# A change to a kernel

A Trainium2 kernel in raw Bass. Each change is traced through the code before it is run; then its result is given, and at the end why.

## The inputs

From the reference program:

~~~python
D_MODEL = 1024
BATCH = 1
SEQ = 256
DEPTH = 2
N_MIXERS = 2
N_POOL_LAYERS = (DEPTH + 1) // 2
N_ATTN_LAYERS = DEPTH // 2
POOL_WINDOWS = (2, 4, 8, 16)
N_POOL_GROUPS = len(POOL_WINDOWS)
POOL_GROUP_DIM = D_MODEL // N_POOL_GROUPS
HEAD_DIM = 64
N_Q_HEADS = D_MODEL // HEAD_DIM
N_KV_HEADS = 4
GQA_GROUP = N_Q_HEADS // N_KV_HEADS
WINDOW = 128
BLOCK = 128
ROPE_THETA = 500000.0
ROT_DIM = HEAD_DIM // 4
D_FF = 2816
LN_EPS = 1e-5
DEEPNORM_ALPHA = (2 * DEPTH) ** 0.25
DEEPNORM_BETA = (8 * DEPTH) ** -0.25
NEG_INF = -1e30
kernel_name = "hybrid_pool_swa_sink_macaron_deepnorm"
_drawn_inputs = setup_inputs
def setup_inputs(seed: int = 0) -> dict:
    key = jax.random.key(seed)
    ks = jax.random.split(key, 16)
    f32 = jnp.float32
    D, F = D_MODEL, D_FF
    QKV = (N_Q_HEADS + 2 * N_KV_HEADS) * HEAD_DIM
    x = jax.random.normal(ks[0], (BATCH, SEQ, D), f32)
    offs = jax.random.randint(ks[1], (BATCH, 1), 0, 1024, dtype=jnp.int32)
    positions = jnp.arange(SEQ, dtype=jnp.int32)[None, :] + offs
    ln_g = 1.0 + 0.02 * jax.random.normal(ks[2], (DEPTH, 3, D), f32)
    ln_b = 0.02 * jax.random.normal(ks[3], (DEPTH, 3, D), f32)
    ffn_w_gate = jax.random.normal(ks[4], (DEPTH, 2, D, F), f32) * D ** -0.5
    ffn_w_up = jax.random.normal(ks[5], (DEPTH, 2, D, F), f32) * D ** -0.5
    ffn_w_down = jax.random.normal(ks[6], (DEPTH, 2, F, D), f32) * (F ** -0.5 * DEEPNORM_BETA)
    pool_w = jax.random.normal(ks[7], (N_POOL_LAYERS, N_POOL_GROUPS, POOL_GROUP_DIM, POOL_GROUP_DIM), f32) * (POOL_GROUP_DIM ** -0.5 * DEEPNORM_BETA)
    pool_b = 0.01 * jax.random.normal(ks[8], (N_POOL_LAYERS, D), f32)
    pool_scale = 1.0 + 0.1 * jax.random.normal(ks[9], (N_POOL_LAYERS, D), f32)
    attn_w_qkv = jax.random.normal(ks[10], (N_ATTN_LAYERS, D, QKV), f32) * D ** -0.5
    attn_b_qkv = 0.01 * jax.random.normal(ks[11], (N_ATTN_LAYERS, QKV), f32)
    attn_sinks = 0.5 * jax.random.normal(ks[12], (N_ATTN_LAYERS, N_Q_HEADS), f32)
    attn_w_o = jax.random.normal(ks[13], (N_ATTN_LAYERS, N_Q_HEADS * HEAD_DIM, D), f32) * ((N_Q_HEADS * HEAD_DIM) ** -0.5 * DEEPNORM_BETA)
    attn_b_o = 0.01 * jax.random.normal(ks[14], (N_ATTN_LAYERS, D), f32)
    return {"x": x, "positions": positions, "ln_g": ln_g, "ln_b": ln_b,
            "ffn_w_gate": ffn_w_gate, "ffn_w_up": ffn_w_up, "ffn_w_down": ffn_w_down,
            "pool_w": pool_w, "pool_b": pool_b, "pool_scale": pool_scale,
            "attn_w_qkv": attn_w_qkv, "attn_b_qkv": attn_b_qkv, "attn_sinks": attn_sinks,
            "attn_w_o": attn_w_o, "attn_b_o": attn_b_o}
def setup_inputs(seed=0):
    import zlib
    import numpy as np
    out = dict(_drawn_inputs(seed))
    spreads = {}
    factors = {'pool_b': 8.0, 'attn_b_qkv': 8.0, 'attn_sinks': 8.0, 'attn_b_o': 8.0}
    for name, (base, spread) in spreads.items():
        noise = np.random.default_rng([zlib.crc32(name.encode()), seed]).standard_normal(out[name].shape)
        drawn = base * np.exp(spread * noise) if base else spread * noise
        out[name] = __import__('jax').numpy.asarray(drawn.astype(out[name].dtype))
    for name, factor in factors.items():
        out[name] = (out[name] * factor).astype(out[name].dtype)
    return out
~~~

## The kernel

This version passes the check below. Parts that the changes do not touch are left out, as marked.

~~~python
import math
from contextlib import ExitStack
import numpy as np
import concourse.bass as bass
from concourse import mybir
P = 128
D = 1024
S = 256
F = 2816
KT = D // P
TT = S // P
UNITS = F // P
FFNS = 4
HD = 64
NQ = 16
NKV = 4
ROT = 16
HALF = ROT // 2
THETA = 500000.0
WINDOWS = (2, 4, 8, 16)
GC = D // len(WINDOWS)
ALPHA = 4.0 ** 0.25
EPS = 1e-5
SCALE = HD ** -0.5
NEG = -1e30
LAST = 3
QKV_UNITS = 6
POOL_UNITS = 2
WO_UNITS = 8
RAW_UNITS = 1
FIRST = 2
WIDE = UNITS - 3
G0 = [0, UNITS, 2 * UNITS, 3 * UNITS + QKV_UNITS]
D0 = [0, UNITS + POOL_UNITS, 2 * UNITS + POOL_UNITS, 3 * UNITS + POOL_UNITS + WO_UNITS]
G_QKV = 3 * UNITS
D_POOL = UNITS
D_WO = 3 * UNITS + POOL_UNITS
X0 = [g - RAW_UNITS for g in G0]
X_QKV = G_QKV - RAW_UNITS
EXTRA = 2
G_SLOTS = 3
D_SLOTS = 4
T_EVENT = {1: 1, 2: 2, 3: 3, 4: 4}
SQUARED = {1: 1, 2: 1, 3: 1, 4: 1, 5: 0}
FFN_NORM = [0, 2, 3, 5]
FFN_EVENT = [0, 1, 2, 4]
QKV_EVENT = 3
def trunk_kernel(nc, x, positions, ln_g, ln_b, w_gate, w_up, w_down, pool_w, pool_b, pool_scale,
# ... lines 49 to 52 left out
    ALU = mybir.AluOpType
    ACT = mybir.ActivationFunctionType
    AX = mybir.AxisListType
    with ExitStack() as ctx:
        def sb(name, shape, dt=f32):
            return ctx.enter_context(nc.sbuf_tensor(name, shape, dt))
        def sem(name):
            return ctx.enter_context(nc.semaphore(name))
# ... lines 61 to 67 left out
        xT_hi, xT_lo = xT[:, :, 0, :], xT[:, :, 1, :]
# ... lines 69 to 105 left out
        ps = ctx.enter_context(nc.psum_tensor("ps", [P, 8, 512], f32))
        ACC = [[ps[:, 2 * t + h, :] for h in range(2)] for t in range(TT)]
        WORK = 4
# ... lines 109 to 170 left out
        pT_ps = sem("pT_ps")
        pT_a = sem("pT_a")
        pT_v = sem("pT_v")
        oT_ps = sem("oT_ps")
        oT_hi_done = sem("oT_hi_done")
        oT_lo_done = sem("oT_lo_done")
        y_done = sem("y_done")
        out_done = sem("out_done")
        WO_AT = ((), (), (2, 3), (), (4, 5), (6,), (7,), ())
        K_PARTS, K_HALVES = ((0, 2), (2, 4), (4, 8)), ((0, 4), (4, 8))
        K_UP = ((0, 4), (4, 6), (6, 8))
        TASKS = [(g, n) for g in range(NKV) for n in range(TT)]
        def ln_scale(n):
            return aux[:, 0:D] if n == 1 else gb[:, 0, :]
        def ln_offset(n):
            return kx[:, 0:D] if n == 1 else aux[:, 0:D] if n == 4 else gb[:, 1, :]
        def square_count(n):
            return sum(m <= n for m in SQUARED)
        def d_count(E):
            return E - (POOL_UNITS if E > D_POOL else 0)
        def pool_raw(j):
            return raw_d[:, (D_POOL // 2) % 2, j, :]
        def after(eng, s, value):
            if not isinstance(value, int) or value > 0:
                eng.wait_ge(s, value)
        def raw_unit(G, half):
            c = raw_g[:, (G // 2) % 2, half, :].rearrange("p (k f) -> p k f", k=KT)
            return c[:, :, (G % 2) * P:(G % 2 + 1) * P]
        def raw_qkv(G, half):
            return raw_g[:, (G // 2) % 2, G % 2, half * 1024:(half + 1) * 1024].rearrange("p (k f) -> p k f", k=KT)
        def g_slot(f, u):
            if f is None:
                return (0, EXTRA, 1, 0, 1, 0)[u]
            if f > 0 and u == 1:
                return EXTRA
            return (u == 0) * (f > 1) if f > 0 and u < 2 else (u - 1) % 2 if f == 1 else u % 2
        def next_splits(f, u, it):
            if 1 <= u < UNITS - 2:
                return [(f, u + 2, it)]
            if f in (1, 2) and u == UNITS - 2:
                return [next_first(f, 0)]
            return []
        def next_first(f, u):
            return (f + 1 if f != 2 else None, u)
        def hT_bank():
            return ACC[0][0].rearrange("p (u s) -> p u s", u=2)
        def tokens_bank(t):
            return ps[:, WORK + 2 + t, :].rearrange("p (u m f) -> p u m f", u=2, m=2)
        def g_half(buf, slot, half):
            return buf[:, slot, half * 1024:(half + 1) * 1024].rearrange("p (k f) -> p k f", k=KT)
        def direct(f, u):
            return u in (0, UNITS - 1) or f > 0 and u == 1
        def split_unit(f, u):
            return (X_QKV + u, G_QKV + u, raw_qkv) if f is None else (X0[f] + u, G0[f] + u, raw_unit)
        def unit_bank(u, m):
            return ps[:, WORK + 2 * (u % 2) + m, :]
        def x_bank(e, t, q):
            return ps[:, WORK + 2 * t + q, :] if e == QKV_EVENT else ACC[t][q]
# ... lines 229 to 233 left out
        def _(sp):
# ... lines 235 to 240 left out
            def load_gate_up(f, c, it=0):
                C = G0[f] // 2 + c
                if f == 0 and c == 2:
                    sp.wait_ge(g_used, RAW_UNITS)
                if f > 0 or c >= 2:
                    sp.wait_ge(g_lo_done, 2 * (X0[f] + 2 * c - 2) + 8 * it)
                dst = raw_g[:, C % 2, :, :].rearrange("p m (k f) -> p m k f", k=KT)
                for m, w in enumerate((gate_v, up_v)):
                    sp.dma_start(dst[:, m], w[f, :, :, bass.ds(2 * P * c + 4 * P * it, 2 * P)]).then_inc(g_in[C % 2], 16)
            def load_down(f, c, it=0):
                E = D0[f] // 2 + c
                after(sp, d_lo_done, d_count(2 * (E - 1)) + 4 * it)
                if E == D_POOL // 2 + 2:
                    sp.wait_ge(acc_done, 8)
                for m in range(2):
                    sp.dma_start(raw_d[:, E % 2, m, :], down_v[f, :, bass.ds(2 * c + m + 4 * it, 1), :].rearrange("p a d -> p (a d)")).then_inc(d_in[E % 2], 16)
            def load_d(E, srcs):
                after(sp, d_lo_done, d_count(2 * (E - 1)))
                for m, src in enumerate(srcs):
                    dst = raw_d[:, E % 2, m, :]
                    sp.dma_start(dst.rearrange("p (g d) -> p g d", g=4) if len(src.shape) == 3 else dst, src).then_inc(d_in[E % 2], 16)
            def load_first(m, k0, k1, s):
                dst = raw_g[:, 0, m, :].rearrange("p (k f) -> p k f", k=KT)
                sp.dma_start(dst[:, k0:k1, :], (gate_v, up_v)[m][0, :, k0:k1, 0:2 * P]).then_inc(s, 16)
# ... lines 265 to 278 left out
            for f in range(FFNS):
# ... lines 280 to 292 left out
                if f == 2:
                    for i, j in enumerate((2, 0, 1)):
                        C = G_QKV // 2 + i
# ... lines 296 to 311 left out
        def _(gp):
# ... lines 313 to 320 left out
            def load_scale(n):
                gp.dma_start(ln_scale(n), ln_g[n // 3, n % 3:n % 3 + 1, :].to_broadcast([P, D])).then_inc(scale_in, 16)
            def load_offset(n):
                gp.dma_start(ln_offset(n), ln_b[n // 3, n % 3:n % 3 + 1, :].to_broadcast([P, D])).then_inc(offset_in, 16)
            def low_half(f, u, half):
                X, G, src = split_unit(f, u)
                gp.wait_ge(g_hi_done, 2 * X + half + 1)
                gp.wait_ge(g_lo_done, 2 * X + half)
                gp.tensor_tensor(g_half(g_lo, g_slot(f, u), half), src(G, half), g_half(g_hi, g_slot(f, u), half).bitcast(f32),
                                 ALU.subtract).then_inc(g_lo_done, 1)
            def attention_pool():
                gp.dma_start(gb[:, 0, :], b_o[0:1, :].to_broadcast([P, D])).then_inc(b_o_in, 16)
                sink(0)
                sink(1)
                gp.wait_ge(res_done, 2)
                load_scale(4)
                for i in range(2, len(TASKS)):
                    if i == 4:
                        gp.wait_ge(qkv_sb, 6)
                        load_offset(4)
                    sink(i)
                low_half(3, 1, 1)
            def sink(i):
                g = TASKS[i][0]
                if i == 0:
                    gp.wait_ge(small_in, 32)
                    gp.wait_ge(h_lo_done, 3 * UNITS)
                elif i > 1:
                    gp.wait_ge(e_done, i - 1)
                gp.tensor_copy(sc[i % 2][:, :, P].rearrange("p (e a) -> p e a", e=2),
                               sinkb[:, 4 * g:4 * g + 4].rearrange("p (a e) -> p e a", e=2)).then_inc(sink_in, 1)
# ... lines 352 to 376 left out
                    gp.dma_start(aux[:, 0:1536], b_qkv[0:1, :].to_broadcast([P, 1536])).then_inc(aux_in, 16)
                elif n == 4:
                    attention_pool()
                for t in range(TT):
                    if n == 0:
                        if t == 1:
                            gp.wait_ge(xn_done, 2)
                        low_half(1, 1, t)
                    elif t == 0 and n in (2, 3):
                        low_half(*next_first(n - 1, 1), 1)
                    gp.wait_ge(stat_done, 2 * n + t + 1)
                    gp.tensor_tensor(rstd[:, t, 1:2], rstd[:, t, 0:1], mhalf[:, :], ALU.pow).then_inc(rstd_done, 1)
        def attention_act(act, g_split, d_split):
            def wo_split(k):
                d_split(D_WO + k)
            def duplicate(t):
                act.wait_ge(qkv_sb, t + 1)
                act.activation(kd[:, t, :, 1, :], kd[:, t, :, 0, :], ACT.Copy).then_inc(dup_done, 1)
            def transposed(c, t):
                act.wait_ge(qkT_ps, 2 * c + t + 1)
                bank = ps[:, (2 if c == 2 else WORK + 2) + t, :].rearrange("p (a s) -> p a s", a=4)
                if c == 0:
                    act.activation(kT[:, :, t * P:(t + 1) * P], bank, ACT.Copy).then_inc(qkT_done, 1)
                else:
                    act.activation(qT[:, 4 * c - 4:4 * c, t * P:(t + 1) * P], bank, ACT.Copy, scale=SCALE).then_inc(qkT_done, 1)
            def diag(i):
                g, n = TASKS[i]
                if n == 1:
                    act.wait_ge(s_done, i + 1)
                    after(act, pT_ps, i - 1)
                    act.activation(sc[i % 2][:, :, 0:P], two_banks[:, :, P:2 * P], ACT.Copy).then_inc(diag_done, 1)
            def exps(i):
                act.wait_ge(m_done, i + 1)
                for h in range(4):
                    ins = act.activation(sc[i % 2][:, h, :], sc[i % 2][:, h, :], ACT.Exp, bias=sm[:, i % 2, 1, h:h + 1],
                                         accum_out=sm[:, i % 2, 3, h:h + 1])
                ins.then_inc(e_done, 1)
            def pT_copy(i):
                if TASKS[i][1] == 0:
                    act.wait_ge(pT_ps, i + 1)
                    act.activation(pT0[:, :, :], ps[:, WORK + 2, :].rearrange("p (h q) -> p h q", h=4), ACT.Copy).then_inc(pT_a, 1)
            def o_hi(i):
                g, n = TASKS[i]
                act.wait_ge(oT_ps, i + 1)
                act.activation(xT_hi[:, 2 * g:2 * g + 2, n * P:(n + 1) * P], ps[:, WORK + 3, 0:2 * P].rearrange("p (a q) -> p a q", a=2),
                               ACT.Copy).then_inc(oT_hi_done, 1)
            g_split(None, 2)
            duplicate(0)
            g_split(None, 3)
            duplicate(1)
            wo_split(0)
            wo_split(1)
            g_split(None, 4)
            transposed(0, 0)
            transposed(0, 1)
            transposed(1, 0)
            g_split(None, 5)
            act.activation(sm[:, 0, 5, 0:1], mhalf[:, :], ACT.Exp)
            transposed(1, 1)
            exps(0)
            diag(1)
            for i in range(len(TASKS)):
                if i >= 1:
                    o_hi(i - 1)
                if i in (0, 2, 6):
                    pT_copy(i)
                if i == 2:
                    transposed(2, 1)
                if i + 1 < len(TASKS):
                    exps(i + 1)
                if i == 4:
                    pT_copy(i)
                if i + 2 < len(TASKS):
                    diag(i + 2)
                if i == 1:
# ... lines 452 to 456 left out
            g_split(3, 1)
            o_hi(len(TASKS) - 1)
            act.activation(sm[:, 0, 5, 0:1], mhalf[:, :], ACT.Silu)
        @block.scalar
        def _(act):
            def g_split(f, u, it=0, halves=(0, 1)):
                X, G, src = split_unit(f, u)
                if halves[0] == 0:
                    if f == 0 and u == 1:
                        for s in gate_in[0:3]:
                            act.wait_ge(s, 16)
                    elif f == 0 and u == 2:
                        act.wait_ge(gate_in[3], 16)
                    else:
                        act.wait_ge(g_in[(G // 2) % 2], 32 * (G // 4 + 1) + 32 * it)
                    if f is None:
                        after(act, g_used, G_QKV + (-1, -2, 0, 1, 3, 4)[u])
                    elif f == 0:
                        after(act, g_used, 0 if u < 3 else G - 1 + 4 * it)
                    else:
                        after(act, g_used, G0[f] + ((-1, -2, 0, 2) if f == 2 else (-1, 0, 0, 2))[u] if u < 4 else G - 1 + 4 * it)
                for half in halves:
                    if f == 0 and u in (1, 2) and half == 1:
                        if u == 1:
                            act.wait_ge(up_low_in, 16)
                        act.wait_ge(g_in[u - 1], 32)
                    act.activation(g_half(g_hi, g_slot(f, u), half), src(G, half), ACT.Copy).then_inc(g_hi_done, 1)
            def d_split(E, it=0):
                if E == 0:
                    act.wait_ge(unit0_in[0], 16)
                else:
                    act.wait_ge(d_in[(E // 2) % 2], 32 * (E // 4 + 1) + 32 * it)
                after(act, d_used, E - D_SLOTS + 1 + 4 * it)
                act.activation(d_hi[:, E % D_SLOTS, :], raw_d[:, (E // 2) % 2, E % 2, :], ACT.Copy).then_inc(d_hi_done, 1)
            def silu_of(f, u, it=0):
                if direct(f, u):
                    act.wait_ge(g_used, G0[f] + u + 1)
                    gate = unit_bank(u, 0)[:, 0:S]
                else:
                    act.wait_ge(gu_done, WIDE * f + u + 4 * it)
                    gate = gu[:, u % 2, 0, :]
                act.activation(gu[:, u % 2, 0, :], gate, ACT.Silu).then_inc(silu_done, 1)
            def low_of(f, u, it=0):
                act.wait_ge(g_used, G0[f] + u + 1 + 4 * it)
                both = ps[:, WORK + 2 * (u % 2):WORK + 2 * (u % 2) + 2, :]
                act.activation(gu[:, u % 2, :, :], both[:, :, S:2 * S], ACT.Copy).then_inc(low_done, 1)
            def h_hi_of(f, u, it=0):
                act.wait_ge(hf_done, UNITS * f + u + 1 + 4 * it)
                act.activation(hT_hi[:, (D0[f] + u) % D_SLOTS, :], hf[:, u % 2, :], ACT.Copy).then_inc(h_hi_done, 1)
            def unit(f, u, it=0):
                ahead = next_splits(f, u, it)
# ... lines 508 to 533 left out
            def silu_tokens(f, t):
                act.wait_ge(*((tokens_done, f) if t == 0 else (g_used, G0[f] + 2)))
                act.activation(gu[:, t, 0, :].rearrange("p (u f) -> p u f", u=2), tokens_bank(t)[:, :, 0, :], ACT.Silu).then_inc(silu_done, 1)
            def first_units(f):
                d_split(D0[f])
                d_split(D0[f] + 1)
                silu_tokens(f, 1)
                g_split(f, 3, halves=(0,))
                act.wait_ge(hT_ps, 2 * f)
                slot = D0[f] % D_SLOTS
                act.activation(hT_hi[:, slot:slot + 2, :], hT_bank(), ACT.Copy).then_inc(h_hi_done, 2)
                g_split(f, 3, halves=(1,))
                d_split(D0[f] + 2)
            def squares(n):
                t = SQUARED[n]
                act.wait_ge(mean_done, square_count(n))
                act.activation(squares_out, xn[:, t, :], ACT.Square, bias=mv[:, t, 1:2], scale=1.0 / 32,
                               accum_out=rstd[:, t, 0:1]).then_inc(var_done, 1)
            def channel_major(e, between=None):
                if e == 0:
                    for t in range(TT):
                        act.wait_ge(tr_done, 2 * t + 2)
                        act.activation(xf[:, t, 4:8, :], x_bank(0, t, 1).rearrange("p (k s) -> p k s", k=4), ACT.Copy).then_inc(xf_up_done, 1)
                for t in range(TT):
                    for q in range(2):
# ... lines 559 to 561 left out
                        act.activation(xT_hi[:, 4 * q:4 * q + 4, t * P:(t + 1) * P], x_bank(e, t, q).rearrange("p (k s) -> p k s", k=4),
                                       ACT.Copy).then_inc(x_hi_done, 1)
                    if t == 0 and between:
                        between()
            def enter(f):
                def between():
                    g_split(f, FIRST, halves=(0,))
                    squares(FFN_EVENT[f])
                    g_split(f, FIRST, halves=(1,))
                channel_major(FFN_EVENT[f], between)
                silu_tokens(f, 0)
# ... lines 573 to 576 left out
            for f in range(FFNS):
# ... lines 578 to 593 left out
                if f == 0:
                    act.wait_ge(d_scaled, POOL_UNITS)
                    for t in range(TT):
                        for c in range(2):
                            act.wait_ge(u_done, 2 * t + c + 1)
                            act.activation(uT[t][:, 4 * c:4 * c + 4, :], ps[:, WORK + 2 * t + c, :].rearrange("p (k s) -> p k s", k=4),
                                           ACT.Copy).then_inc(u_sb, 1)
                    enter(1)
                if f == 1:
# ... lines 603 to 609 left out
        def rotary_tables(dve, link):
# ... lines 611 to 618 left out
            A = [ang[:, i] for i in range(8)]
# ... lines 620 to 637 left out
        def attention_dve(dve, link, g_split, d_split, residual_bias):
            def rotate(v, tmp_a, tmp_b, heads, t):
                cos, sin, nsin = (rot[:, t, c, :].rearrange("p (a j) -> p a j", a=1).to_broadcast([P, heads, HALF]) for c in range(3))
                lo, hi = v[:, :, 0:HALF], v[:, :, HALF:ROT]
                dve.tensor_tensor(tmp_a[:, :, 0:HALF], lo, cos, ALU.mult)
                dve.tensor_tensor(tmp_a[:, :, HALF:ROT], hi, cos, ALU.mult)
                dve.tensor_tensor(tmp_b[:, :, 0:HALF], hi, nsin, ALU.mult)
                link(dve.tensor_tensor(tmp_b[:, :, HALF:ROT], lo, sin, ALU.mult))
                return dve.tensor_tensor(v[:, :, 0:ROT], tmp_a, tmp_b, ALU.add)
            def chunk(c, t):
# ... lines 648 to 654 left out
                else:
                    lo = 512 * (c - 1)
                    flat, heads = q_sb[:, t, :], 8
                    v = flat.rearrange("p (h d) -> p h d", h=8)
                    if c == 2:
                        dve.wait_ge(qkT_ps, 2 + t + 1)
                    link(dve.tensor_tensor(flat, src, aux[:, lo:lo + 512], ALU.add))
                after(dve, qkv_sb, 2 * c + t)
                tmp = rtmp[:, :, 0:heads, :]
                rotate(v, tmp[:, 0], tmp[:, 1], heads, t).then_inc(qkv_sb, 1)
            def scores(i):
                g, n = TASKS[i]
                s = sc[i % 2]
                if n == 0:
                    dve.wait_ge(s_done, i + 1)
                    after(dve, pT_ps, i - 1)
                    ins = dve.tensor_tensor(s[:, :, 0:P], two_banks[:, :, 0:P], cst[:, 1:2, :].to_broadcast([P, 4, P]), ALU.add)
                else:
                    dve.wait_ge(diag_done, g + 1)
                    ins = dve.copy_predicated(s[:, :, 0:P], cst[:, 2:3, :].bitcast(i32).to_broadcast([P, 4, P]), two_banks[:, :, 0:P])
                ins.then_inc(s_sb, 1)
            def maxima(i):
                s = sc[i % 2]
                dve.wait_ge(s_sb, i + 1)
                dve.wait_ge(sink_in, i + 1)
                dve.tensor_reduce(sm[:, i % 2, 1, :], s[:, :, :], axis=AX.X, op=ALU.max, negate=True).then_inc(m_done, 1)
            def probabilities(i):
                st = sm[:, i % 2]
                dve.wait_ge(e_done, i + 1)
                link(dve.reciprocal(st[:, 0, :], st[:, 3, :]))
                dve.tensor_tensor(sc[i % 2][:, :, 0:P], sc[i % 2][:, :, 0:P], st[:, 0, :].rearrange("p (h a) -> p h a", a=1).to_broadcast([P, 4, P]), ALU.mult).then_inc(p_done, 1)
            def pT_masked(i):
                if TASKS[i][1] == 1:
                    dve.wait_ge(pT_ps, i + 1)
                    src = ps[:, WORK + 2, :].rearrange("p (h q) -> p h q", h=4)
                    dve.tensor_tensor(pT1[:, 1], src, cst[:, 3:4, :].to_broadcast([P, 4, P]), ALU.mult)
                    dve.tensor_tensor(pT1[:, 0], src, prevT[:, :, :].to_broadcast([P, 4, P]), ALU.mult).then_inc(pT_v, 1)
            def o_lo(i):
                g, n = TASKS[i]
                dve.wait_ge(oT_hi_done, i + 1)
                at = slice(2 * g, 2 * g + 2), slice(n * P, (n + 1) * P)
                dve.tensor_tensor(xT_lo[:, at[0], at[1]], ps[:, WORK + 3, 0:2 * P].rearrange("p (a q) -> p a q", a=2),
                                  xT_hi[:, at[0], at[1]].bitcast(f32), ALU.subtract).then_inc(oT_lo_done, 1)
            dve.wait_ge(sin_done, 1)
            link(dve.tensor_scalar(rot[:, :, 2, :], rot[:, :, 1, :], -1.0, None, ALU.mult))
            dve.wait_ge(aux_in, 48)
            dve.wait_ge(cst_in, 16)
            dve.wait_ge(x_lo_done, 4 * QKV_EVENT + 4)
            link(dve.tensor_scalar(prevT[:, 0, :], cst[:, 3, :], -1.0, 1.0, ALU.mult, ALU.add))
            chunk(0, 0)
            g_split(None, 2)
            chunk(0, 1)
            g_split(None, 3)
            d_split(D_WO)
            d_split(D_WO + 1)
            g_split(None, 4)
            dve.wait_ge(b_o_in, 16)
            chunk(1, 0)
            residual_bias(0, gb[:, 0, :])
            chunk(1, 1)
            g_split(None, 5, halves=(0,))
            scores(0)
            maxima(0)
            g_split(None, 5, halves=(1,))
            probabilities(0)
            scores(1)
            maxima(1)
            residual_bias(1, gb[:, 0, :])
            for i in range(len(TASKS)):
                if i >= 1:
                    o_lo(i - 1)
                if i == 6:
                    g_split(3, 0, halves=(1,))
                pT_masked(i)
                if TASKS[i][1] == 0:
                    if i + 2 < len(TASKS):
                        scores(i + 2)
                        maxima(i + 2)
                    probabilities(i + 1)
                    if i == 0:
                        chunk(2, 0)
                elif i == 1:
# ... lines 737 to 739 left out
                    maxima(3)
                elif i + 2 < len(TASKS):
                    probabilities(i + 1)
                    scores(i + 2)
                    maxima(i + 2)
                for k in WO_AT[i]:
                    d_split(D_WO + k)
                if i == 3:
                    g_split(3, 0, halves=(0,))
            g_split(3, 1, halves=(0,))
            return lambda: o_lo(len(TASKS) - 1)
        @block.vector
        def _(dve):
            count = [0]
            def note(ins):
                count[0] += 1
                ins.then_inc(order, 1)
                return count[0]
            def link(ins):
                dve.wait_ge(order, note(ins))
            def g_split(f, u, it=0, halves=(0, 1)):
                X, G, src = split_unit(f, u)
                for half in halves:
                    dve.wait_ge(g_hi_done, 2 * X + half + 1 + 8 * it)
                    dve.tensor_tensor(g_half(g_lo, g_slot(f, u), half), src(G, half), g_half(g_hi, g_slot(f, u), half).bitcast(f32), ALU.subtract).then_inc(g_lo_done, 1)
            def d_split(E, it=0):
                dve.wait_ge(d_hi_done, d_count(E) + 1 + 4 * it)
                dve.tensor_tensor(d_lo[:, E % D_SLOTS, :], raw_d[:, (E // 2) % 2, E % 2, :], d_hi[:, E % D_SLOTS, :].bitcast(f32), ALU.subtract).then_inc(d_lo_done, 1)
            def gate_up_sum(f, u, it=0):
                dve.wait_ge(low_done, WIDE * f + u + 4 * it)
                both = ps[:, WORK + 2 * (u % 2):WORK + 2 * (u % 2) + 2, :]
                dve.tensor_tensor(gu[:, u % 2, :, :], both[:, :, 0:S], gu[:, u % 2, :, :], ALU.add).then_inc(gu_done, 1)
            def h_of(f, u, it=0):
                dve.wait_ge(silu_done, UNITS * f + u + 1 + 4 * it)
                up = unit_bank(u, 1)[:, 0:S] if direct(f, u) else gu[:, u % 2, 1, :]
                dve.tensor_tensor(hf[:, u % 2, :], gu[:, u % 2, 0, :], up, ALU.mult).then_inc(hf_done, 1)
            def h_lo_of(f, u, it=0):
                dve.wait_ge(h_hi_done, UNITS * f + u + 1 + 4 * it)
                slot = (D0[f] + u) % D_SLOTS
                dve.tensor_tensor(hT_lo[:, slot, :], hf[:, u % 2, :], hT_hi[:, slot, :].bitcast(f32), ALU.subtract).then_inc(h_lo_done, 1)
            def unit(f, u, it=0):
                ahead = next_splits(f, u, it)
# ... lines 782 to 803 left out
            def h_tokens(f, t):
                dve.wait_ge(silu_done, UNITS * f + t + 1)
                dve.tensor_tensor(hf[:, t, :].rearrange("p (u f) -> p u f", u=2), gu[:, t, 0, :].rearrange("p (u f) -> p u f", u=2),
                                  tokens_bank(t)[:, :, 1, :], ALU.mult).then_inc(hf_done, 1)
            def first_units(f):
                d_split(D0[f])
                h_tokens(f, 1)
                d_split(D0[f] + 1)
                g_split(f, 3, halves=(0,))
                dve.wait_ge(h_hi_done, UNITS * f + 2)
                slot = D0[f] % D_SLOTS
                dve.tensor_tensor(hT_lo[:, slot:slot + 2, :], hT_bank(), hT_hi[:, slot:slot + 2, :].bitcast(f32), ALU.subtract).then_inc(h_lo_done, 2)
                g_split(f, 3, halves=(1,))
                d_split(D0[f] + 2)
            def enter(f, last_low=None):
                e = FFN_EVENT[f]
                layer_norm(e, lambda: x_lo(e, 0), last_low)
                x_lo(e, 1)
                h_tokens(f, 0)
                g_split(f, FIRST)
            HALVES = [slice(512 * h, 512 * (h + 1)) for h in range(2)]
            def residual_sum(n, t, h):
                coef = (1.0 if n in (1, 4) else 0.5) / ALPHA
                dve.wait_ge(acc_done, 4 * n + 2 * t + h + 1)
                if n == 4:
                    dve.wait_ge(res_done, t + 1)
                total = {"accum_out": sums[:, h:h + 1]} if SQUARED.get(n) == t else {}
                link(dve.scalar_tensor_tensor(xn[:, t, HALVES[h]], ACC[t][h], coef, xn[:, t, HALVES[h]], ALU.mult, ALU.add, **total))
            def mean(n, t):
                for h in range(2):
                    residual_sum(n, t, h)
                dve.tensor_scalar(mv[:, t, 1:2], sums[:, 0:1], sums[:, 1:2], -1.0 / (32 * D), ALU.add, ALU.mult).then_inc(mean_done, 1)
                link(dve.tensor_scalar(mv[:, t, 0:1], sums[:, 0:1], sums[:, 1:2], 1.0 / D, ALU.add, ALU.mult))
            def squared_variance(n, t):
                dve.wait_ge(var_done, square_count(n))
                dve.tensor_scalar(rstd[:, t, 0:1], rstd[:, t, 0:1], EPS / ALPHA ** 2, None, ALU.add).then_inc(stat_done, 1)
            def half_stats(n, t, h):
                residual_sum(n, t, h)
                note(dve.bn_stats(stats[:, h, :], xn[:, t, HALVES[h]]))
            def variance(n, t, last_low=None):
                if last_low:
                    last_low()
                dve.wait_ge(order, count[0])
                link(dve.bn_aggr(mv[:, t, :], stats[:, :, :].rearrange("p a b -> p (a b)")))
                dve.tensor_scalar(rstd[:, t, 0:1], mv[:, t, 1:2], EPS / ALPHA ** 2, None, ALU.add).then_inc(stat_done, 1)
            def centre(n, t):
                if t == 0:
                    dve.wait_ge(scale_in, 16 * (n + 1))
                for h in range(2):
                    out_ = centred[:, HALVES[h]] if n == 5 and t == 0 else xn[:, t, HALVES[h]]
                    dve.scalar_tensor_tensor(out_, xn[:, t, HALVES[h]], mv[:, t, 0:1], ln_scale(n)[:, HALVES[h]],
                                             ALU.subtract, ALU.mult).then_inc(cen_done, 1)
            def scale(n, t):
                if t == 0:
                    if n == 0:
                        dve.wait_ge(bias_done, 3)
                    else:
                        dve.wait_ge(offset_in, 16 * (n + 1))
                dve.wait_ge(rstd_done, 2 * n + t + 1)
                for h in range(2):
                    dve.wait_ge(cen_done, 4 * n + 2 * t + h + 1)
                    in_ = centred[:, HALVES[h]] if n == 5 and t == 0 else xn[:, t, HALVES[h]]
                    dve.scalar_tensor_tensor(xn[:, t, HALVES[h]], in_, rstd[:, t, 1:2], ln_offset(n)[:, HALVES[h]],
                                             ALU.mult, ALU.add).then_inc(xn_done if n < 5 else y_done, 1)
# ... lines 868 to 881 left out
            def last_norm(n):
                mean(n, 0)
                centre(n, 0)
                squared_variance(n, 0)
                half_stats(n, 1, 0)
                scale(n, 0)
                half_stats(n, 1, 1)
                variance(n, 1)
                centre(n, 1)
                scale(n, 1)
            def x_lo(e, t):
                for q in range(2):
                    dve.wait_ge(x_hi_done, 4 * e + 2 * t + q + 1)
                    at = slice(4 * q, 4 * q + 4), slice(t * P, (t + 1) * P)
                    dve.tensor_tensor(xT_lo[:, at[0], at[1]], x_bank(e, t, q).rearrange("p (k s) -> p k s", k=4), xT_hi[:, at[0], at[1]].bitcast(f32),
                                      ALU.subtract).then_inc(x_lo_done, 1)
            def residual_bias(t, bias):
                dve.scalar_tensor_tensor(xn[:, t, :], bias, 1.0 / ALPHA, xn[:, t, :], ALU.mult, ALU.add).then_inc(res_done, 1)
# ... lines 900 to 934 left out
        def pool_maps(pe, t, groups):
            if t == 0:
                pe.wait_ge(d_scaled, POOL_UNITS)
            for g in groups:
                if g % 2 == 0:
                    pe.wait_ge(u_sb, 2 * t + g // 2 + 1)
                for j in range(2):
                    ins = pe.matmul(ACC[t][g // 2][:, (g % 2) * GC:(g % 2 + 1) * GC], uT[t][:, 2 * g + j, :],
                                    pool_raw(j)[:, g * GC:(g + 1) * GC], start=j == 0, stop=j == 1)
                if g % 2 == 1:
                    ins.then_inc(acc_done, 1)
        def pool_pe(pe, last_down):
            def means(t, src, columns, first, last):
                for k in range(KT):
                    if k % 4 == 0 and t == src:
                        pe.wait_ge(xn_done, 2 * t + k // 4 + 1)
                    out_ = ps[:, WORK + 2 * t + k // 4, (k % 4) * P:(k % 4 + 1) * P]
                    ins = pe.matmul(out_, xn[:, src, k * P:(k + 1) * P], band[:, k // 2, columns:columns + P],
                                    start=first and k % 4 == 0, stop=last and k % 4 == 3)
                    if t == 1 and src == 0 and k == 0:
                        ins.then_inc(d_used, 1)
                    elif last and k % 4 == 3:
                        ins.then_inc(u_done, 1)
# ... lines 958 to 965 left out
        def attention_pe(pe, three, down, transposes, last_down):
            ident = cst[:, 0, :]
            e = QKV_EVENT
            def qkv(c, half, t, used=False, part=None, d_counted=False, lows=range(4)):
                X, slot = X_QKV + 2 * c + half, g_slot(None, 2 * c + half)
                bank = ps[:, (2 * c + t) % 4, :]
                tok = slice(t * P, (t + 1) * P)
                if part != 1:
                    if c == 0:
                        pe.wait_ge(x_hi_done, 4 * e + 2 * t + half + 1)
                    if c == 2 and half == 0:
                        pe.wait_ge(qkv_sb, t + 1)
                    for j in range(4):
                        if t == 0 and j % 2 == 0:
                            pe.wait_ge(g_lo_done, 2 * X + j // 2 + 1)
                        w_hi, w_lo = (b[:, slot, 512 * j:512 * (j + 1)] for b in (g_hi, g_lo))
                        k = 4 * half + j
                        ins = pe.matmul(bank, xT_hi[:, k, tok], w_hi, start=k == 0, stop=False)
                        if j == 0 and (used or d_counted):
                            ins.then_inc(d_used if d_counted else g_used, 1)
                        pe.matmul(bank, xT_hi[:, k, tok], w_lo, start=False, stop=False)
                if part != 0:
                    if c == 0:
                        pe.wait_ge(x_lo_done, 4 * e + 2 * t + half + 1)
                    for j in lows:
                        k = 4 * half + j
                        last = pe.matmul(bank, xT_lo[:, k, tok], g_hi[:, slot, 512 * j:512 * (j + 1)], start=False, stop=k == KT - 1)
                    return last
            def to_channels(c, t, used=False):
                if c == 0:
                    pe.wait_ge(dup_done, t + 1)
                    pe.wait_ge(x_lo_done, 4 * e + 4)
                else:
                    pe.wait_ge(qkv_sb, 2 * c + t + 1)
                    if c == 1:
                        pe.wait_ge(qkT_done, t + 1)
                for j in range(4):
                    src = kd[:, t, j, :, :].rearrange("p e d -> p (e d)") if c == 0 else q_sb[:, t, P * j:P * (j + 1)]
                    last = pe.transpose(ps[:, (2 if c == 2 else WORK + 2) + t, P * j:P * (j + 1)], src, ident)
                    if j == 0 and used:
                        last.then_inc(g_used, 1)
                last.then_inc(qkT_ps, 1)
            def scores(i):
                g, n = TASKS[i]
                if i == 0:
                    pe.wait_ge(hf_done, 3 * UNITS)
                if i in (0, 1, 4, 5):
                    pe.wait_ge(qkT_done, {0: 3, 1: 4, 4: 5, 5: 6}[i])
                after(pe, s_sb, i)
                for a in range(2):
                    for e in range(2):
                        rows = slice(HD * e, HD * (e + 1))
                        last = pe.matmul(two_banks[:, 2 * e + a, 0:(n + 1) * P], qT[rows, 2 * g + a, n * P:(n + 1) * P],
                                         kT[rows, g, 0:(n + 1) * P], start=True, stop=True)
                last.then_inc(s_done, 1)
            def probs_T(i):
                if i == 0:
                    pe.wait_ge(qkT_done, 3)
                pe.wait_ge(p_done, i + 1)
                for h in range(4):
                    last = pe.transpose(ps[:, WORK + 2, P * h:P * (h + 1)], sc[i % 2][:, h, 0:P], ident)
                last.then_inc(pT_ps, 1)
            def values(i):
                g, n = TASKS[i]
                pe.wait_ge(pT_a if n == 0 else pT_v, g + 1)
                after(pe, oT_lo_done, i)
                if i == 0:
                    pe.wait_ge(qkT_done, 4)
                parts = [(vd[:, 0, g, :], pT0[:, :, :])] if n == 0 else [(vd[:, t, g, :], pT1[:, t]) for t in range(TT)]
                for j, (v, p) in enumerate(parts):
                    for e in range(2):
                        last = pe.matmul(ps[HD * e:HD * (e + 1), WORK + 3, 0:2 * P], v, p[:, 2 * e:2 * e + 2, :].rearrange("p a q -> p (a q)"),
                                         start=j == 0, stop=j == len(parts) - 1)
                        if i == 1 and j == 0 and e == 0:
                            last.then_inc(g_used, 1)
                last.then_inc(oT_ps, 1)
            def wo(k, ts=(0, 1), hs=(0, 1)):
                if ts[0] == 0:
                    pe.wait_ge(oT_lo_done, 2 * (k // 2) + (2 if ts[-1] == 1 else 1))
                    if k == 0:
                        pe.wait_ge(qkT_done, 6)
                else:
                    pe.wait_ge(oT_lo_done, 2 * (k // 2) + 2)
                down(D_WO + k, xT_hi[:, k, :], xT_lo[:, k, :], ts, k == 0, k == WO_UNITS - 1, hs=hs)
            transposes(e, 0)
            last_down(2)
            qkv(0, 0, 0, part=0, d_counted=True)
            qkv(0, 1, 0, part=0)
            qkv(0, 0, 0, part=1)
            qkv(0, 1, 0, part=1, lows=range(2))
            transposes(e, 1)
            qkv(0, 1, 0, part=1, lows=range(2, 4)).then_inc(qkv_done, 1)
            qkv(0, 0, 1).then_inc(g_used, 1)
            qkv(0, 1, 1).then_inc(qkv_done, 1)
            qkv(1, 0, 0, used=True)
            qkv(1, 0, 1).then_inc(g_used, 1)
# ... lines 1062 to 1072 left out
            probs_T(0)
            scores(2)
            qkv(2, 1, 0, part=1).then_inc(qkv_done, 1)
            values(0)
            scores(3)
            probs_T(1)
            qkv(2, 1, 1).then_inc(qkv_done, 1)
            to_channels(2, 0)
            values(1)
            scores(4)
            probs_T(2)
            to_channels(2, 1)
            values(2)
            wo(0)
            for i in range(3, len(TASKS)):
                if i + 2 < len(TASKS):
                    scores(i + 2)
                probs_T(i)
                if i < 6:
                    wo(i - 2)
                else:
                    wo(4, (i - 6,))
                if i == 7:
                    for h in range(2):
                        for k in (6, 7):
                            wo(k, (0,), hs=(h,))
                values(i)
                if i == 6:
                    wo(5, (0,))
            wo(5, (1,))
            for h in range(2):
                for k in range(6, 8 - h):
                    wo(k, (1,), hs=(h,))
        @block.tensor
        def _(pe):
            ident = cst[:, 0, :]
            def three(out_, l_hi, l_lo, r_hi, r_lo, start, stop):
                pe.matmul(out_, l_hi, r_hi, start=start, stop=False)
                pe.matmul(out_, l_hi, r_lo, start=False, stop=False)
                return pe.matmul(out_, l_lo, r_hi, start=False, stop=stop)
            def raw_gate():
                for part, (k0, k1) in enumerate(K_PARTS):
                    pe.wait_ge(gate_in[part], 16)
                    if part != 1:
                        pe.wait_ge((xf_lo_done, xf_up_done)[k0 // 4], 2)
                    for k in range(k0, k1):
                        pe.matmul(unit_bank(0, 0)[:, 0:S], raw_unit(0, 0)[:, k, :], xf[:, :, k, :], start=k == 0, stop=k == KT - 1)
            def raw_up():
                pe.wait_ge(up_low_in, 16)
                for k in range(KT):
                    if k == 4:
                        pe.wait_ge(g_in[0], 32)
                    last = pe.matmul(unit_bank(0, 1)[:, 0:S], raw_unit(0, 1)[:, k, :], xf[:, :, k, :], start=k == 0, stop=k == KT - 1)
                last.then_inc(g_used, 1)
            def gate_up_tokens(f, t, part=None):
                e, first = FFN_EVENT[f], g_slot(f, 0)
                out_, tok = ps[:, WORK + 2 + t, :], slice(t * P, (t + 1) * P)
                w_hi, w_lo = (b[:, first:EXTRA + 1:EXTRA - first, :].rearrange("p u (m k f) -> p u m k f", m=2, k=KT) for b in (g_hi, g_lo))
                if t == 0 and part == 0:
                    pe.wait_ge(g_lo_done, 2 * (X0[f] + 2))
                for k in range(KT if part != 1 else 0):
                    if k % 4 == 0:
                        pe.wait_ge(x_hi_done, 4 * e + 2 * t + k // 4 + 1)
                    ins = pe.matmul(out_, xT_hi[:, k, tok], w_hi[:, :, :, k, :], start=k == 0, stop=False)
                    if f > 1 and t == 0 and k == 0:
                        ins.then_inc(d_used, 1)
# ... lines 1139 to 1147 left out
            def h_transposes(f, t):
                pe.wait_ge(hf_done, UNITS * f + t + 1)
                for u in range(2):
                    last = pe.transpose(hT_bank()[:, u, t * P:(t + 1) * P], hf[:, t, u * P:(u + 1) * P], ident)
                last.then_inc(hT_ps, 1)
            def gate_up(f, u, it=0, ms=(0, 1)):
# ... lines 1154 to 1172 left out
                if ms[-1] == 1:
                    last.then_inc(g_used, 1)
            def down(E, l_hi, l_lo, ts, first, final, it=0, hs=(0, 1)):
                if ts[0] == 0:
                    pe.wait_ge(d_lo_done, d_count(E) + 1 + 4 * it)
                for t in ts:
                    for h in hs:
                        w_hi, w_lo = (b[:, E % D_SLOTS, 512 * h:512 * (h + 1)] for b in (d_hi, d_lo))
                        tok = slice(t * P, (t + 1) * P)
                        last = three(ACC[t][h], l_hi[:, tok], l_lo[:, tok], w_hi, w_lo, first, final)
                        if final:
                            last.then_inc(acc_done, 1)
                if not final and ts[-1] == TT - 1 and hs[-1] == 1:
                    last.then_inc(d_used, 1)
            def ffn_down(f, u, ts=(0, 1), it=0, hs=(0, 1)):
                if ts[0] == 0:
                    pe.wait_ge(h_lo_done, UNITS * f + u + 1 + 4 * it)
                if u == 0:
                    pe.wait_ge(x_lo_done, 4 * FFN_EVENT[f] + 4)
                E = D0[f] + u
                final = u == UNITS - 1
                down(E, hT_hi[:, E % D_SLOTS, :], hT_lo[:, E % D_SLOTS, :], ts, u == 0, final, it, hs)
            def last_down(f):
                ffn_down(f, UNITS - 1, (1,), hs=(1,))
            def transposes(e, t, used=0):
                for q in range(2):
                    pe.wait_ge(*((xn_done, 4 * e + 2 * t + q + 1) if e > 0 else (x_in[t], 16)))
                    for k in range(4 * q, 4 * q + 4):
                        last = pe.transpose(x_bank(e, t, q)[:, (k % 4) * P:(k % 4 + 1) * P], xn[:, t, k * P:(k + 1) * P], ident)
                        if k == 0 and used:
                            last.then_inc(d_used, used)
                    last.then_inc(tr_done, 1)
# ... lines 1205 to 1259 left out
_INS = ["x", "positions", "ln_g", "ln_b", "ffn_w_gate", "ffn_w_up", "ffn_w_down", "pool_w", "pool_b", "pool_scale",
        "attn_w_qkv", "attn_b_qkv", "attn_sinks", "attn_w_o", "attn_b_o"]
def pool_bands():
    full = np.zeros((4, S, S), np.float64)
    for g, win in enumerate(WINDOWS):
        for s in range(S):
            lo = max(s + 1 - win, 0)
            full[g, lo:s + 1, s] = 1.0 / (s + 1 - lo)
            full[g, s, s] -= 1.0
    return np.concatenate([full[:, :P, :], full[:, P:, P:]], axis=2).astype(np.float32)
def attention_masks():
    q, j = np.arange(P)[:, None], np.arange(P)[None, :]
    eye = (q == j)
    return np.stack([eye, (j > q) * NEG, j > q, j >= q]).astype(np.float32)
def kernel(**inputs):
# ... lines 1275 to 1279 left out
    for name, a in named:
        a = np.ascontiguousarray(a)
        arrays[f"in_{name}"] = a
        args.append(nc.dram_tensor(f"in_{name}", a.shape, mybir.dt.from_np(a.dtype), kind="ExternalInput").ap())
    args.append(nc.dram_tensor("out_y", (1, S, D), mybir.dt.float32, kind="ExternalOutput").ap())
# ... lines 1285 to 1288 left out
~~~

## The check

Each version is built for the chip and then run in the instruction-level simulator with its race detector on. The run must end, and the outputs must be finite and agree with the reference within bounds. A version can fail by a data race, a semaphore race, a deadlock, NaN or inf, wrong values, a read of memory that it has not written, or a refusal by the build. The simulator fills memory that was never written with NaN and refuses most reads of bytes that still belong to an earlier tile.

## Change 1, to the kernel above

~~~diff
--- before.py
+++ after.py
@@ -180,6 +180,7 @@
         K_PARTS, K_HALVES = ((0, 2), (2, 4), (4, 8)), ((0, 4), (4, 8))
         K_UP = ((0, 4), (4, 6), (6, 8))
         TASKS = [(g, n) for g in range(NKV) for n in range(TT)]
+        PAIRED = (3, 5)
         def ln_scale(n):
             return aux[:, 0:D] if n == 1 else gb[:, 0, :]
         def ln_offset(n):
@@ -386,6 +387,11 @@
                         low_half(*next_first(n - 1, 1), 1)
                     gp.wait_ge(stat_done, 2 * n + t + 1)
                     gp.tensor_tensor(rstd[:, t, 1:2], rstd[:, t, 0:1], mhalf[:, :], ALU.pow).then_inc(rstd_done, 1)
+        def o_views(i):
+            n = TASKS[i][1]
+            both = slice(0 if i in PAIRED else n * P, (n + 1) * P)
+            src = ps[:, WORK + 3, 2 * both.start:2 * both.stop]
+            return both, src.rearrange("p (n a q) -> p n a q", a=2, q=P)
         def attention_act(act, g_split, d_split):
             def wo_split(k):
                 d_split(D_WO + k)
@@ -418,8 +424,8 @@
             def o_hi(i):
                 g, n = TASKS[i]
                 act.wait_ge(oT_ps, i + 1)
-                act.activation(xT_hi[:, 2 * g:2 * g + 2, n * P:(n + 1) * P], ps[:, WORK + 3, 0:2 * P].rearrange("p (a q) -> p a q", a=2),
-                               ACT.Copy).then_inc(oT_hi_done, 1)
+                both, src = o_views(i)
+                act.activation(xT_hi[:, 2 * g:2 * g + 2, both].rearrange("p a (n q) -> p n a q", q=P), src, ACT.Copy).then_inc(oT_hi_done, 2 if i in PAIRED else 1)
             g_split(None, 2)
             duplicate(0)
             g_split(None, 3)
@@ -436,7 +442,7 @@
             exps(0)
             diag(1)
             for i in range(len(TASKS)):
-                if i >= 1:
+                if i >= 1 and i not in (3, 5):
                     o_hi(i - 1)
                 if i in (0, 2, 6):
                     pT_copy(i)
@@ -692,9 +698,9 @@
             def o_lo(i):
                 g, n = TASKS[i]
                 dve.wait_ge(oT_hi_done, i + 1)
-                at = slice(2 * g, 2 * g + 2), slice(n * P, (n + 1) * P)
-                dve.tensor_tensor(xT_lo[:, at[0], at[1]], ps[:, WORK + 3, 0:2 * P].rearrange("p (a q) -> p a q", a=2),
-                                  xT_hi[:, at[0], at[1]].bitcast(f32), ALU.subtract).then_inc(oT_lo_done, 1)
+                both, src = o_views(i)
+                lo, hi = (x[:, 2 * g:2 * g + 2, both].rearrange("p a (n q) -> p n a q", q=P) for x in (xT_lo, xT_hi))
+                dve.tensor_tensor(lo, src, hi.bitcast(f32), ALU.subtract).then_inc(oT_lo_done, 2 if i in PAIRED else 1)
             dve.wait_ge(sin_done, 1)
             link(dve.tensor_scalar(rot[:, :, 2, :], rot[:, :, 1, :], -1.0, None, ALU.mult))
             dve.wait_ge(aux_in, 48)
@@ -721,7 +727,7 @@
             maxima(1)
             residual_bias(1, gb[:, 0, :])
             for i in range(len(TASKS)):
-                if i >= 1:
+                if i >= 1 and i not in (3, 5):
                     o_lo(i - 1)
                 if i == 6:
                     g_split(3, 0, halves=(1,))
@@ -1022,31 +1028,31 @@
                 if i == 0:
                     pe.wait_ge(qkT_done, 3)
                 pe.wait_ge(p_done, i + 1)
+                if i in (3, 5):
+                    pe.wait_ge(pT_a, i // 2 + 1)
                 for h in range(4):
                     last = pe.transpose(ps[:, WORK + 2, P * h:P * (h + 1)], sc[i % 2][:, h, 0:P], ident)
                 last.then_inc(pT_ps, 1)
             def values(i):
                 g, n = TASKS[i]
                 pe.wait_ge(pT_a if n == 0 else pT_v, g + 1)
-                after(pe, oT_lo_done, i)
+                after(pe, oT_lo_done, i - n)
                 if i == 0:
                     pe.wait_ge(qkT_done, 4)
                 parts = [(vd[:, 0, g, :], pT0[:, :, :])] if n == 0 else [(vd[:, t, g, :], pT1[:, t]) for t in range(TT)]
                 for j, (v, p) in enumerate(parts):
                     for e in range(2):
-                        last = pe.matmul(ps[HD * e:HD * (e + 1), WORK + 3, 0:2 * P], v, p[:, 2 * e:2 * e + 2, :].rearrange("p a q -> p (a q)"),
+                        last = pe.matmul(ps[HD * e:HD * (e + 1), WORK + 3, 2 * P * n:2 * P * (n + 1)], v, p[:, 2 * e:2 * e + 2, :].rearrange("p a q -> p (a q)"),
                                          start=j == 0, stop=j == len(parts) - 1)
                         if i == 1 and j == 0 and e == 0:
                             last.then_inc(g_used, 1)
                 last.then_inc(oT_ps, 1)
             def wo(k, ts=(0, 1), hs=(0, 1)):
-                if ts[0] == 0:
-                    pe.wait_ge(oT_lo_done, 2 * (k // 2) + (2 if ts[-1] == 1 else 1))
-                    if k == 0:
+                for t in ts:
+                    if k == 0 and t == 0:
                         pe.wait_ge(qkT_done, 6)
-                else:
-                    pe.wait_ge(oT_lo_done, 2 * (k // 2) + 2)
-                down(D_WO + k, xT_hi[:, k, :], xT_lo[:, k, :], ts, k == 0, k == WO_UNITS - 1, hs=hs)
+                    pe.wait_ge(oT_lo_done, 2 * (k // 2) + t + 1)
+                    down(D_WO + k, xT_hi[:, k, :], xT_lo[:, k, :], (t,), k == 0, k == WO_UNITS - 1, hs=hs)
             transposes(e, 0)
             last_down(2)
             qkv(0, 0, 0, part=0, d_counted=True)
@@ -1082,7 +1088,6 @@
             scores(4)
             probs_T(2)
             to_channels(2, 1)
-            values(2)
             wo(0)
             for i in range(3, len(TASKS)):
                 if i + 2 < len(TASKS):
@@ -1096,7 +1101,10 @@
                     for h in range(2):
                         for k in (6, 7):
                             wo(k, (0,), hs=(h,))
-                values(i)
+                if i in (3, 5):
+                    values(i - 1)
+                if i != 4:
+                    values(i)
                 if i == 6:
                     wo(5, (0,))
             wo(5, (1,))
~~~

### Trace

1. The diff, hunk by hunk.
 - `PAIRED = (3, 5)`: tasks (1,1) and (2,1), since task i is 2g+n.
 - `o_views(i)`: token slice and the matching columns of bank `WORK + 3` (bank 7).
 - `o_hi`: ACT reads bank 7 into `xT_hi`; `oT_hi_done` rises by 2 for a paired task.
 - ACT loop: `o_hi(2)` and `o_hi(4)` are dropped.
 - `o_lo`: the same view on DVE; `oT_lo_done` rises by 2 for a paired task.
 - DVE loop: `o_lo(2)` and `o_lo(4)` are dropped.
 - `probs_T`: new wait on `pT_a` for i = 3, 5.
 - `values`: the `oT_lo_done` wait becomes i - n; output moves to columns 256n..256n+255 of bank 7.
 - `wo`: one wait and one `down` call per t.
 - PE order: `values(2)` and `values(4)` move next to `values(3)` and `values(5)`.

2. Names, shapes and legality. `o_views` is defined at the level of `attention_act`, where `ps`, `WORK`, `TASKS` and `PAIRED` are visible.
 - i=0: `both` 0:128, source columns 0:256.
 - i=1 or 7: `both` 128:256, source 256:512.
 - i=3: `both` 0:256, source 0:512, which is one whole 2 KiB bank.
 The source is (n, a, q). `values` writes 256n + 128a + q, with e in partitions 64e.., so the columns agree. The destination `p a (n q) -> p n a q` has three free dims. The Trainium skill describes the DVE two-tensor layout as three 3-D patterns, and the partition is carried separately from element steps, so three fit. DVE takes one PSUM input (`src`) and one SBUF input (`hi`); fp32 in PSUM is only read. Widths are at most 512 per matmul. Legal.

3. Do the `start` flags of `values(3)` damage the result of `values(2)` in the other half of the bank? `values(2)` is a single part with start and stop. `values(3)` j=0 then clears the written bits of bank 7 in its quadrants. The skill's PSUM page says first_mm clears bits, not data, and a group that is already complete has nothing left to add. In `values(3)`, e=0 covers partitions 0-63 and e=1 covers 64-127, so neither clears the other before j=1 adds. The finished columns stay intact.

4. Semaphore totals. `oT_ps` rises 1, 2, (3, 4), (5, 6), 7, 8. ACT runs `o_hi` for 0, 1, 3, 5, 6, 7, so `oT_hi_done` goes 1, 2, 4, 6, 7, 8. Its waits are 1, 2, 4, 6, 7, 8 on `oT_ps`. DVE's waits of i+1 on `oT_hi_done` are the same numbers, and `oT_lo_done` follows. No value is missed, and each semaphore has one incrementing engine. An increment above 1 also stands in `then_inc(h_hi_done, 2)`.

5. `values(1)` now has `after(pe, oT_lo_done, 0)`, which is no wait. It writes columns 256:512 of bank 7 while `o_hi(0)` and `o_lo(0)` read columns 0:256. Disjoint columns would still be a bank collision. Is anything else ordering them? `values(1)` waits `pT_v >= 1`. That comes from `pT_masked(1)` on DVE, in loop trip i=1, which begins with `o_lo(0)`. DVE is strict FIFO, and a later operation does not start before the earlier one's pipe has emptied. `o_lo(0)` itself waits `oT_hi_done >= 1`, so ACT's read is over too. The order o_hi(0), o_lo(0), pT_masked(1), values(1) holds.

6. The same question for the last trip: `values(7)` waits `oT_lo_done >= 6`, which does not cover `o_lo(6)`. It also waits `pT_v >= 4`, from `pT_masked(7)` in DVE trip 7, after `o_lo(6)`. Ordered by that. Middle trips: `values(2)` and `values(3)` wait 2 (`o_lo(1)`); `values(4)` and `values(5)` wait 4 (`o_lo(3)`); `values(6)` waits 6 (`o_lo(5)`). Readers of a pair wait `oT_ps >= 4` or 6, that is, both writes. No reader overlaps a writer.

7. Bank `WORK + 2` and the pT buffers after the move. Previously `values(2)`'s `pT_a` wait preceded `probs_T(3)`. Now `probs_T(3)` itself waits `pT_a >= 3 // 2 + 1 = 2`, the copy of task 2; `probs_T(5)` waits 3, the copy of task 4. `probs_T(4)` follows `values(3)`, with `pT_v >= 2`; `probs_T(6)` follows `values(5)`, with `pT_v >= 3`; `probs_T(7)` follows `values(6)`, with `pT_a >= 4`.
 Could `pT_copy(4)` overwrite `pT0` before `values(2)` reads it? It waits `pT_ps >= 5`, from `probs_T(4)`, issued after `values(2)`; the skill states that matmuls complete in program order. `pT_copy(6)` waits 7, after `values(4)`. `pT_masked(5)` waits 6, after `values(3)`; `pT_masked(7)` waits 8, after `values(5)`. Both buffers survive until read.

8. `wo` split by t. `down` waits `d_lo_done` only when ts[0] is 0, so the t=0 call waits before t=1. `d_used` rises only for t=1 with hs ending in 1 and not for the final k, so once for each k from 0 to 6, as before. `acc_done` counts per (t, h). `qkT_done >= 6` still precedes k=0, covering banks 2 and 3. Waits: `wo(0)` 1 then 2; `wo(2)` 3 then 4; `wo(4, (0,))` 5. Every read of `xT` therefore follows its `o_lo`.

9. Deadlock? Trip 3: PE `scores(5)`, `probs_T(3)`, `wo(1)` (needs 2, from `o_lo(1)`), `values(2)`, `values(3)`. `pT_copy(2)` is in ACT trip 2 and needs `pT_ps >= 3`, from the earlier `probs_T(2)`. `pT_masked(3)` opens DVE trip 3 and needs `pT_ps >= 4`. DVE then runs `probabilities(4)` (exps(4), ACT trip 3) and `scores(5)` (diag(5), needing `s_done` 6 and `pT_ps` 4, both available). No `o_hi` blocks ACT trip 3.
 Trip 4: `o_hi(3)` needs `oT_ps` 4, issued in PE trip 3. PE `scores(6)` needs `s_sb` 6 and `probs_T(4)` needs `p_done` 5, both from DVE trip 3; `wo(2)` then meets `o_lo(3)`.
 Trip 5: `pT_copy(4)` needs `pT_ps` 5, so `probs_T(5)` proceeds; `pT_masked(5)` needs 6; `values(4)` and `values(5)` follow.
 Trip 6: `wo(4, (0,))` waits 5, now met by `o_lo(5)` at the head of DVE trip 6, fed by ACT `o_hi(5)` and PE trip 5. No cycle.
 Trip 7: `o_lo(6)` gives 7 for `wo(6)` and `wo(7)` at t=0; the closing `o_lo(7)` gives 8.
 ACT's calls for `wo_split(2)` onward are left out. Their slot wait for k=5 needs `wo(1)` and for k=7 needs `wo(3)`, both of which stand in PE order before the values of their trip.

10. Early writes to `xT`: `o_hi(3)` writes k = 2, 3 for both token halves. `wo(0)` and `wo(1)` read k = 0, 1, and all `qkv` reads precede `values(1)` on PE, so nothing live is overwritten. After the block, tokens for FFN 3 enter bank 7 only after PE's `oT_lo_done >= 8` wait.

11. Weighing. No fault was found in columns, counts, slots or order. The riskiest new access is `values(1)` (and `values(7)`) writing bank 7 without its old `oT_lo_done` wait; `pe.wait_ge(pT_a if n == 0 else pT_v, g + 1)`, with `o_lo(i - 1)` ahead of `pT_masked(i)` on DVE, closes it. Remaining doubt lies in the left-out lines and in how the builder treats the four-dimensional views. The forecast is a pass.

Verdict before the run: it passes the check (chance of passing: 88 in 100).

### Result

The version passed the check.

## Why change 1 passed

A near version failed with a data race:

~~~text
PsumBankConflict: PSUM bank conflict (core 0): DVE READ(ps) and the earlier Activation READ(ps) both use PSUM bank 7, partitions 0-31, and nothing orders them: the earlier instruction is Activation instruction #471 and engine DVE is only synchronized with Activation instructions through #470.
Prior Instruction I-1173 : ACT Activation wait:S[oT_ps]>=4 out=[dt.float32r@xT_set+1152:[[4096, 128], [512, 2], [1, 128]]] in=[dt.float32@ps_set+3840:[[4096, 128], [1, 256]], 0, 1, 0] func=ActivationFunctionType.Copy  update:S[oT_hi_done]++1
[cut]
~~~

From that version to this one (the hunks that bear on the fault; one other is left out):

~~~diff
--- before.py
+++ after.py
@@ -387,4 +388,9 @@
                     gp.wait_ge(stat_done, 2 * n + t + 1)
                     gp.tensor_tensor(rstd[:, t, 1:2], rstd[:, t, 0:1], mhalf[:, :], ALU.pow).then_inc(rstd_done, 1)
+        def o_views(i):
+            n = TASKS[i][1]
+            both = slice(0 if i in PAIRED else n * P, (n + 1) * P)
+            src = ps[:, WORK + 3, 2 * both.start:2 * both.stop]
+            return both, src.rearrange("p (n a q) -> p n a q", a=2, q=P)
         def attention_act(act, g_split, d_split):
             def wo_split(k):
@@ -418,7 +424,7 @@
             def o_hi(i):
                 g, n = TASKS[i]
-                act.wait_ge(oT_ps, i + (2 if i in (2, 4) else 1))
-                act.activation(xT_hi[:, 2 * g:2 * g + 2, n * P:(n + 1) * P], ps[:, WORK + 3, 2 * P * n:2 * P * (n + 1)].rearrange("p (a q) -> p a q", a=2),
-                               ACT.Copy).then_inc(oT_hi_done, 1)
+                act.wait_ge(oT_ps, i + 1)
+                both, src = o_views(i)
+                act.activation(xT_hi[:, 2 * g:2 * g + 2, both].rearrange("p a (n q) -> p n a q", q=P), src, ACT.Copy).then_inc(oT_hi_done, 2 if i in PAIRED else 1)
             g_split(None, 2)
             duplicate(0)
@@ -438,6 +444,4 @@
             for i in range(len(TASKS)):
                 if i >= 1 and i not in (3, 5):
-                    if i in (4, 6):
-                        o_hi(i - 2)
                     o_hi(i - 1)
                 if i in (0, 2, 6):
@@ -695,7 +699,7 @@
                 g, n = TASKS[i]
                 dve.wait_ge(oT_hi_done, i + 1)
-                at = slice(2 * g, 2 * g + 2), slice(n * P, (n + 1) * P)
-                dve.tensor_tensor(xT_lo[:, at[0], at[1]], ps[:, WORK + 3, 2 * P * n:2 * P * (n + 1)].rearrange("p (a q) -> p a q", a=2),
-                                  xT_hi[:, at[0], at[1]].bitcast(f32), ALU.subtract).then_inc(oT_lo_done, 1)
+                both, src = o_views(i)
+                lo, hi = (x[:, 2 * g:2 * g + 2, both].rearrange("p a (n q) -> p n a q", q=P) for x in (xT_lo, xT_hi))
+                dve.tensor_tensor(lo, src, hi.bitcast(f32), ALU.subtract).then_inc(oT_lo_done, 2 if i in PAIRED else 1)
             dve.wait_ge(sin_done, 1)
             link(dve.tensor_scalar(rot[:, :, 2, :], rot[:, :, 1, :], -1.0, None, ALU.mult))
@@ -725,6 +729,4 @@
             for i in range(len(TASKS)):
                 if i >= 1 and i not in (3, 5):
-                    if i in (4, 6):
-                        o_lo(i - 2)
                     o_lo(i - 1)
                 if i == 6:
~~~

The change puts two tasks' outputs into the two halves of PSUM bank 7, so the place most likely to break is two engines touching that bank at once. Disjoint columns do not help: the Trainium skill's PSUM page says two engines on the same bank and quadrant collide, reads against reads included.

The near version shows this. It drained a pair with two calls on each engine, `o_hi(i - 2)` then `o_hi(i - 1)`, and the same for `o_lo`. DVE's first `o_lo` waits only for ACT's first `o_hi` through `dve.wait_ge(oT_hi_done, i + 1)`, so it may read bank 7 while ACT's second copy reads it. The message names ACT I-1173, with `wait:S[oT_ps]>=4`, 256 elements per partition and `update:S[oT_hi_done]++1`, as unordered with a DVE read; DVE was synchronised one ACT instruction short. The DVE side is likely `o_lo(2)`.

Here `o_views` makes one 512-column ACT read per pair, `.then_inc(oT_hi_done, 2 if i in PAIRED else 1)`, and one DVE read that waits for 4 or 6. ACT's next read of the bank waits for a later `values`, which follows that `o_lo`. For `values(1)` and `values(7)`, the `pT_v` wait sits behind `o_lo(0)` and `o_lo(6)` on DVE.

The trace in hindsight. The forecast was right. Steps 4 and 5 decided it: the paired increment of 2 makes DVE's waits 1, 2, 4, 6, 7, 8 cover all of ACT's reads, and `pT_v` orders the two `values` calls that lost their old wait. Step 6 checks PE writes against both readers; the ACT-read against DVE-read pair, which the near version broke, is closed only implicitly by step 4.

One sentence of step 5 is too strong: a later DVE operation can start before the earlier one's pipe has emptied when nothing holds it. The order that step 5 draws stands, because DVE is strict FIFO and `pT_v` rises only when `pT_masked` completes. Step 9 rested partly on left-out `wo_split` calls. The pass settles that the four-dimensional views build and that the run ends; the chip was not run.

To carry over. When two results share one PSUM bank and two engines drain it in turn, check that the second engine's wait covers every read of that bank the first may still be making, disjoint columns included.
